# A change to a kernel

A Trainium2 kernel in Tile. Each change is traced through the code before it is run; then its result is given, and at the end why.

## The inputs

From the reference program:

~~~python
D_MODEL = 1024
BATCH = 1
SEQ = 2048
DEPTH = 1
DEC_BATCH = 1
DEC_SEQ = 64
PAST_LEN = 4096
CHUNK = 64
D_MIX = D_MODEL
D_DELTA = D_MIX // 2
D_POOL = D_MIX - D_DELTA
N_DHEADS = 4
HEAD_DIM = D_DELTA // N_DHEADS
D_QKV = 3 * D_DELTA
CONV_W = 4
POOL_WINDOWS = (2, 4, 8, 16)
N_POOL_GROUPS = len(POOL_WINDOWS)
POOL_GROUP = D_POOL // N_POOL_GROUPS
POOL_HIST = max(POOL_WINDOWS) - 1
D_IN = D_QKV + D_DELTA + 2 * N_DHEADS + D_POOL
D_FF = -(-8 * D_MODEL // (3 * 256)) * 256
EPS = 1e-6
kernel_name = "hybrid_gdn_pool_stream_step"
_drawn_inputs = setup_inputs
def setup_inputs(seed: int = 0) -> dict:
    key = jax.random.key(seed)
    ks = jax.random.split(key, 24)
    nrm = lambda k, shape, s: jax.random.normal(k, shape, jnp.float32) * s
    dt = jnp.exp(jax.random.uniform(ks[8], (DEPTH, N_DHEADS), jnp.float32, np.log(1e-3), np.log(0.1)))
    return {
        "x_prompt": nrm(ks[0], (BATCH, SEQ, D_MODEL), 1.0),
        "x_sample": nrm(ks[1], (DEC_BATCH, DEC_SEQ, D_MODEL), 1.0),
        "state_conv": nrm(ks[2], (DEPTH, DEC_BATCH, CONV_W - 1, D_QKV), 1.0),
        "state_delta": nrm(ks[3], (DEPTH, DEC_BATCH, N_DHEADS, HEAD_DIM, HEAD_DIM), 0.3),
        "state_pool": nrm(ks[4], (DEPTH, DEC_BATCH, POOL_HIST, D_POOL), 1.0),
        "norm1_w": 1.0 + nrm(ks[5], (DEPTH, D_MODEL), 0.05),
        "w_in": nrm(ks[6], (DEPTH, D_MODEL, D_IN), D_MODEL ** -0.5),
        "conv_w": nrm(ks[7], (DEPTH, CONV_W, D_QKV), CONV_W ** -0.5),
        "a_log": jnp.log(jax.random.uniform(ks[9], (DEPTH, N_DHEADS), jnp.float32, 1.0, 16.0)),
        "dt_bias": dt + jnp.log(-jnp.expm1(-dt)),
        "onorm_w": 1.0 + nrm(ks[10], (DEPTH, HEAD_DIM), 0.05),
        "pool_w": nrm(ks[11], (DEPTH, N_POOL_GROUPS, POOL_GROUP, POOL_GROUP), POOL_GROUP ** -0.5),
        "pool_scale": 1.0 + nrm(ks[12], (DEPTH, D_POOL), 0.1),
        "w_out": nrm(ks[13], (DEPTH, D_MIX, D_MODEL), D_MIX ** -0.5),
        "norm2_w": 1.0 + nrm(ks[14], (DEPTH, D_MODEL), 0.05),
        "w_gate": nrm(ks[15], (DEPTH, D_MODEL, D_FF), D_MODEL ** -0.5),
        "w_up": nrm(ks[16], (DEPTH, D_MODEL, D_FF), D_MODEL ** -0.5),
        "w_down": nrm(ks[17], (DEPTH, D_FF, D_MODEL), D_FF ** -0.5),
        "normf_w": 1.0 + nrm(ks[18], (D_MODEL,), 0.05),
    }
def setup_inputs(seed=0):
    import zlib
    import numpy as np
    out = dict(_drawn_inputs(seed))
    spreads = {}
    factors = {'onorm_w': 2.68}
    for name, (base, spread) in spreads.items():
        noise = np.random.default_rng([zlib.crc32(name.encode()), seed]).standard_normal(out[name].shape)
        drawn = base * np.exp(spread * noise) if base else spread * noise
        out[name] = __import__('jax').numpy.asarray(drawn.astype(out[name].dtype))
    for name, factor in factors.items():
        out[name] = (out[name] * factor).astype(out[name].dtype)
    return out
~~~

## The kernel

This version passes the check below. Parts that the changes do not touch are left out, as marked.

~~~python
import math
from contextlib import ExitStack
import concourse.bass as bass
import concourse.tile as tile
from concourse import mybir
from concourse._compat import with_exitstack
F16 = mybir.dt.float16
BF16 = mybir.dt.bfloat16
F32 = mybir.dt.float32
F32R = mybir.dt.float32r
AF = mybir.ActivationFunctionType
ALU = mybir.AluOpType
PSUM = bass.MemoryType.PSUM
DRAM = bass.MemoryType.DRAM
P = 128
D = 1024
KT = D // P
SEQ = 2048
DEC = 64
NTOK = SEQ + DEC
C = 128
NF = 22
EPS = 1e-6
NH = 4
WIN = (2, 4, 8, 16)
HP = 15
PB = (384, 512, 384, 384, 384)
NB = tuple(n + (DEC if j == 0 else 0) for j, n in enumerate(PB))
T0 = tuple(sum(NB[:j]) for j in range(len(NB)))
NBLK = len(PB)
MB = max(NB)
SO = PB[0] + 3
PSO = PB[0] + HP
HALF = NTOK // 2
HSUBS = ((0, 352), (352, 352), (704, 352))
LASTSUBS = ((0, 400), (400, 400), (800, 256))
FGROUPS = (4, 4, 4, 4, 3, 3)
OUT_AFTER = 1
@with_exitstack
def hybrid_kernel(ctx, tc, a, o):
    nc = tc.nc
    act = nc.scalar.activation
    tt = nc.vector.tensor_tensor
    ts = nc.vector.tensor_scalar
    stt = nc.vector.scalar_tensor_tensor
    clock = {"pe": 0.0}
    chains = []
    def cost(n, dt):
        clock["pe"] += n * (1.67e-3 if dt == F32 else 0.427e-3) + 0.005
    def mm(out, lhsT, rhs, start, stop):
        nc.tensor.matmul(out, lhsT, rhs, start=start, stop=stop)
        n = 1
        for d in out.shape[1:]:
            n *= d
        cost(n, rhs.dtype)
    def transpose(out, in_, identity):
        nc.tensor.transpose(out, in_, identity)
        cost(out.shape[-1], F16)
    class Chain:
        def __init__(self, gen, after=0.0):
            self.gen, self.at, self.gate, self.done = gen, clock["pe"] + after, None, False
            chains.append(self)
        def step(self):
            try:
                r = next(self.gen)
            except StopIteration:
                self.done = True
                chains.remove(self)
                return
            if callable(r):
                self.gate, r = r, 0.0
            self.at = clock["pe"] + r
        def runnable(self):
            if self.gate is not None and self.gate():
                self.gate = None
            return self.gate is None
    def pump():
        for c in list(chains):
            if c.runnable() and c.at <= clock["pe"]:
                c.step()
    def drain(until=lambda: False):
        while chains and not until():
            c = min((c for c in chains if c.runnable()), key=lambda c: c.at)
            if c.at > clock["pe"]:
                clock["lost"] = clock.get("lost", 0) + c.at - clock["pe"]
                clock["pe"] = c.at
            c.step()
    nc.scalar.preload_act_table_set("natural_log_exp_and_others")
    cpool = ctx.enter_context(tc.tile_pool(name="cpool", bufs=1))
    wpool = ctx.enter_context(tc.tile_pool(name="wpool", bufs=1))
    opool = ctx.enter_context(tc.tile_pool(name="opool", bufs=1))
    dpool = ctx.enter_context(tc.tile_pool(name="dpool", bufs=1, space=DRAM))
    psp = ctx.enter_context(tc.tile_pool(name="psp", bufs=1, space=PSUM))
    p1 = ExitStack()
    bp = p1.enter_context(tc.tile_pool(name="bp", bufs=1))
    cp1 = p1.enter_context(tc.tile_pool(name="cp1", bufs=1))
    gp = p1.enter_context(tc.tile_pool(name="gp", bufs=1))
    x2d = dpool.tile([KT, P, NTOK], F32, tag="x2d", name="x2d")
    def psmm(name):
        return psp.tile([P, 512], F32, tag="mm", name=name, bufs=PSM)
    def psg(name):
        return psp.tile([P, 512], F32, tag="g", name=name, bufs=8 - PSM)
    x0 = [opool.tile([P, 4, NB[0]], F32, tag="op", name=f"x0_{i}", bufs=4) for i in range(2)]
    S0 = (0, NB[0] // 2), (NB[0] // 2, NB[0] // 2)
    for lo, n in S0:
        for i in range(2):
            nc.sync.dma_start(out=x0[i][:, :, lo : lo + n],
                              in_=a["xT"][4 * i : 4 * i + 4, :, lo : lo + n].rearrange("k p t -> p k t"))
    CW = a["consts"].shape[1]
    consts = cp1.tile([P, CW], F32, tag="consts", name="consts")
    ones = cpool.tile([P, P], F32, tag="ones", name="ones")
    nc.vector.memset(ones, 1.0)
    epsc = cpool.tile([P, 1], F32, tag="epsc", name="epsc")
    nc.vector.memset(epsc, EPS)
    onec = cpool.tile([P, 1], F32, tag="onec", name="onec")
    nc.vector.memset(onec, 1.0)
    qsc = cpool.tile([P, 1], F32, tag="qsc", name="qsc")
    nc.vector.memset(qsc, -0.5 * math.log(128.0))
    nw = cpool.tile([P, 3 * KT], F32, tag="nw", name="nw")
    nc.sync.dma_start(out=nw, in_=a["nw"])
    n1w, n2w, nfw = (nw[:, i * KT : (i + 1) * KT] for i in range(3))
    plan = []
    for j in range(NBLK):
        win = [("win", m) for m in range(21)]
        at = 5 + 4 * OUT_AFTER
        plan += win[:at] + ([("wout", m) for m in range(KT)] if j else []) + win[at:]
    plan += [("wout", m) for m in range(KT)] + [("wout3", 0)]
    for hh in range(2):
        f0 = 0
        for gi, G in enumerate(FGROUPS):
            for f in range(f0, f0 + G):
                plan += [("wg", f), ("wu", f)]
            for r in range(len(LASTSUBS) if hh == 1 and gi == len(FGROUPS) - 1 else 1):
                plan += [("wd", m, f0, G) for m in range(KT)]
            f0 += G
    ready = []
    state = {"at": 0}
    def prep():
        key = plan[state["at"]]
        state["at"] += 1
        n = 1024
        raw = wpool.tile([P, 1024], F32, tag="wraw", name=f"wraw{state['at']}", bufs=2)
        dst = raw
        if key[0] == "wout3":
            src = a["wout"][:, :, 3 * P : 4 * P].rearrange("m p c -> p m c")
            dst = raw.rearrange("p (m c) -> p m c", c=P)
        elif key[0] == "wd":
            _, m, f0, G = key
            n = G * P
            dst, src = raw[:, :n], a["wd"][m, :, f0 * P : (f0 + G) * P]
        else:
            src = a[key[0]][key[1]]
        nc.sync.dma_start(out=dst, in_=src)
        hl = wpool.tile([P, 2, 1024], F32R, tag="wsp", name=f"wsp{state['at']}", bufs=2)
        nc.scalar.copy(hl[:, 0, :n], raw[:, :n])
        tt(hl[:, 1, :n], raw[:, :n], hl[:, 0, :n].bitcast(F32), ALU.subtract)
        ready.append((key, hl))
    def weights(*key):
        while state["at"] < len(plan) and len(ready) < AHEAD + 1:
            prep()
        k, hl = ready.pop(0)
        assert k == key, (k, key)
        return hl
    def dense(ps, w, acts, lo, n):
        for i, (k, t) in enumerate(acts):
            ks = slice(k * P, (k + 1) * P)
            for q, (wi, ai) in enumerate(((0, 0), (0, 1), (1, 0))):
                mm(ps[:, :n], w[:, wi, ks], t[:, ai, lo : lo + n],
                   start=(i == 0 and q == 0), stop=(i == len(acts) - 1 and q == 2))
            pump()
    def split(dst, sl, src):
        nc.scalar.copy(dst[:, 0, sl], src)
        tt(dst[:, 1, sl], src, dst[:, 0, sl].bitcast(F32), ALU.subtract)
    class Block:
        def __init__(self, j):
            self.j, self.t0, self.NB, self.PB = j, T0[j], NB[j], PB[j]
            self.dec = j == 0
            self.o = None
            self.nch = self.PB // C
            self.segs = [(0, self.PB, 0)] + ([(self.PB, DEC, SO)] if self.dec else [])
            self.psegs = [(0, self.PB, 0)] + ([(self.PB, DEC, PSO)] if self.dec else [])
            self.YW = SO + DEC if self.dec else self.PB
            self.PW = HP + (PSO + DEC if self.dec else self.PB)
    def stream_x(src, nm, t0, width):
        def get(k, lo, n):
            t = wpool.tile([P, MB], F32, tag="xs", name=f"{nm}{k}_{t0 + lo}", bufs=4)
            nc.sync.dma_start(out=t[:, :n], in_=src[k, :, t0 + lo : t0 + lo + n])
            return t[:, :n]
        return get
    def rstd(tag, r, src, subs, pool, ttag, tbufs, eng):
        for lo, n in subs:
            rs = r[:, lo : lo + n]
            for k in range(KT):
                x = src(k, lo, n)
                if k == 0:
                    act(rs, x, AF.Square)
                else:
                    sq = pool.tile([P, 516], F32, tag=ttag, name=f"sq{k}{tag}{lo}", bufs=tbufs)
                    act(sq[:, :n], x, AF.Square)
                    eng.tensor_tensor(out=rs, in0=rs, in1=sq[:, :n], op=ALU.add)
                yield LAT_STAT
            yield 3 * LAT_STAT
            ps = psg(f"rp{tag}{lo}")
            mm(ps[:, :n], ones, rs, start=True, stop=True)
            act(rs, ps[:, :n], AF.Ln, bias=epsc, scale=1.0 / D)
            act(rs, rs, AF.Exp, scale=-0.5)
    def run(gen):
        for _ in gen:
            pass
    from_x0 = lambda k, lo, n: x0[k // 4][:, k % 4, lo : lo + n]
    def norm_stats(B):
        B.r = gp.tile([P, MB], F32, tag="acc", name=f"acc{B.j}")
        if B.j == 0:
            run(rstd("n1_0", B.r, from_x0, S0, gp, "ext", 4, nc.vector))
        else:
            Chain(rstd(f"n1_{B.j}", B.r, stream_x(a["xT"], "xa", B.t0, B.NB), [(0, B.NB)], gp, "ext", 4, nc.gpsimd))
    def norm_apply(B):
        B.h = [(k, bp.tile([P, 2, MB], F32R, tag=f"h{k}", name=f"h{k}_{B.j}")) for k in range(KT)]
        src = stream_x(a["xT"], "xb", B.t0, B.NB)
        for lo, n in S0 if B.j == 0 else [(0, B.NB)]:
            for k in range(KT):
                t = from_x0(k, lo, n) if B.j == 0 else src(k, lo, n)
                stt(t, t, n1w[:, k : k + 1], B.r[:, lo : lo + n], ALU.mult, ALU.mult)
                split(B.h[k][1], slice(lo, lo + n), t)
    def project(B, m):
        w = weights("win", m)
        ps = psmm(f"pp{B.j}_{m}")
        dense(ps, w, B.h, 0, B.NB)
        return ps
    B = Block(0)
    norm_stats(B)
    nc.sync.dma_start(out=consts, in_=a["consts"])
    norm_apply(B)
    names = {}
    at = 0
    for nm, w in CONSTS:
        names[nm] = consts[:, at : at + w]
        at += w
    assert at == CW
    ident, convw, onw, psc = names["ident"], names["convw"].rearrange("p (m t) -> p m t", t=4), names["onw"], names["psc"]
    pcnt = names["pcnt"].rearrange("p (g t) -> p g t", t=16)
    poolw = names["poolw"].rearrange("p (g t) -> p g t", t=P)
# ... lines 243 to 247 left out
    coef = cp1.tile([64, 1], F32, tag="coef", name="coef")
    act(coef, alog, AF.Exp)
    ts(coef, coef, -1.0, None, ALU.mult)
    sel_f = gp.tile([64, 4, P], F32, tag="w2", name="sel_f", bufs=2)
    nc.sync.dma_start(out=sel_f, in_=a["sel"])
    selp = cp1.tile([64, 4, P], F32R, tag="selp", name="selp")
    nc.vector.tensor_copy(selp, sel_f)
    seln = cp1.tile([64, 4, 1], F32R, tag="seln", name="seln")
    ts(seln, sel_f[:, :, 0:1], -1.0, None, ALU.mult)
    lm_f = gp.tile([P, 8, P], F32, tag="w2", name="lm_f", bufs=2)
    nc.sync.dma_start(out=lm_f, in_=a["lmask"])
    lmask = cp1.tile([P, 7, P], F16, tag="lmask", name="lmask")
    nc.vector.tensor_copy(lmask, lm_f[:, :7])
    negm = cp1.tile([P, 4, P], BF16, tag="negm", name="negm")
    for i in range(4):
        nc.vector.tensor_copy(negm[:, i, :], lm_f[:, 7])
    id16 = cp1.tile([P, P], F16, tag="id16", name="id16")
    nc.vector.tensor_copy(id16, ident)
    idbf = cp1.tile([P, P], BF16, tag="idbf", name="idbf")
    nc.vector.tensor_copy(idbf, ident)
    chist = cp1.tile([P, 12, 3], F32, tag="chist", name="chist")
    nc.vector.memset(chist, 0.0)
    phist = cp1.tile([P, 4, HP], F32, tag="phist", name="phist")
    nc.vector.memset(phist, 0.0)
    Sp = cp1.tile([P, NH, P], F32, tag="Sp", name="Sp")
    nc.vector.memset(Sp, 0.0)
    def bc(t, nch, n):
        return t.unsqueeze(1).to_broadcast([t.shape[0], nch, n])
    class Gdn:
        def __init__(self, tag, B, h, Yqk, Yvz, off, n, nch, c0, S, otok):
            self.tag, self.B, self.h, self.Yqk, self.Yvz = tag, B, h, Yqk, Yvz
            self.off, self.n, self.nch, self.c0, self.S, self.otok = off, n, nch, c0, S, otok
            self.small = "s" if n < C else ""
            self.prior, self.done, self.front_done = None, False, False
            self.W = n * nch
        def gt(self, shape, dt, t, bufs=1):
            return gp.tile(shape, dt, tag=t + self.small, name=f"{t}_{self.tag}", bufs=1 if self.small else bufs)
        def big(self, dt, t, bufs=1):
            return self.gt([P, 1, DEC] if self.small else [P, 4, C], dt, t, bufs)
        def three(self, ps):
            return ps[: self.n, : self.W].rearrange("p (c n) -> p c n", n=self.n)
        def front(self):
            tag, h, n, nch, off, W, c0, B = self.tag, self.h, self.n, self.nch, self.off, self.W, self.c0, self.B
            Yqk, gt, big, three = self.Yqk, self.gt, self.big, self.three
            EC, Ghl = B.EC, B.Ghl
            sl = slice(off, off + W)
            cs = slice(0, nch)
            sq = gt([P, 2, DEC] if self.small else [P, 2, 516], F32, "w2", 2)
            act(sq[:, :, :W], Yqk[:, :, sl], AF.Square)
            yield 1.5
            KQ = self.KQ = gt([P, 1, 2, DEC] if self.small else [P, 4, 2, C], F32, "KQ", 3)
            for i in range(2):
                ps = psg(f"ss{i}_{tag}")
                mm(ps[:, :W], ones, sq[:, i, :W], start=True, stop=True)
                act(sq[:, i, :W], ps[:, :W], AF.Ln, bias=epsc)
                if i == 0:
                    act(sq[:, i, :W], sq[:, i, :W], AF.Exp, scale=-0.5, bias=qsc)
                else:
                    act(sq[:, i, :W], sq[:, i, :W], AF.Exp, scale=-0.5)
                tt(KQ[:, cs, 1 - i, :], Yqk[:, i, sl].rearrange("p (c n) -> p c n", n=n),
                   sq[:, i, :W].rearrange("p (c n) -> p c n", n=n), ALU.mult)
            yield lambda: self.prior is None or self.prior.front_done
            gb = psg(f"gb_{tag}")
            mm(gb[:, :W], selp[:, h, :], Ghl[:, sl], start=True, stop=True)
            EG = self.EG = big(F32, "EG", 2)
            act(EG[:, cs], gb[:, :W].rearrange("p (c n) -> p c n", n=n), AF.Exp)
            dd = psg(f"dd_{tag}")
            mm(dd[:, :W], selp[:, h, :], Ghl[:, sl], start=True, stop=False)
            for c in range(nch):
                mm(dd[:, c * n : (c + 1) * n], Ghl[:, off + c * n : off + c * n + P],
                   seln[:, h, :].to_broadcast([64, n]), start=False, stop=False)
            mm(dd[:, :W], idbf, negm[:, cs, :n], start=False, stop=True)
            Gam = self.QKG = big(F32, "Gam", 2)
            act(Gam[:n, cs], three(dd), AF.Exp)
            U = big(F32, "Gst")
            nc.gpsimd.tensor_tensor(out=U[:n, cs], in0=Gam[:n, cs], in1=bc(ident[:n, :n], nch, n), op=ALU.subtract)
# ... lines 324 to 336 left out
            T = V = None
            nlev = n.bit_length() - 1
            for l in range(nlev):
# ... lines 340 to 365 left out
                T, V = Tn, Vn
                yield LAT_TV
            F = big(F32, "F")
# ... lines 369 to 374 left out
            X = V
            for i in range(2):
# ... lines 377 to 383 left out
                X = Xn
# ... lines 385 to 432 left out
        def all(self):
            yield from self.front()
            self.front_done = True
            if self.prior is not None:
                yield lambda: self.prior.done
            yield from self.seq()
            self.done = True
    def rows(B):
        j, YW, nch = B.j, B.YW, B.nch
        Ghl = B.Ghl = gp.tile([64, 516], F32R, tag="Ghl", name=f"Ghl{j}", bufs=2)
        EC = B.EC = gp.tile([P, 5, 12], F32, tag="EC", name=f"EC{j}", bufs=2)
        nB = B.nB = gp.tile([P, 5, 4], F32, tag="nB", name=f"nB{j}", bufs=2)
        xr = gp.tile([64, 516], F32, tag="w2", name=f"xr{j}", bufs=2)
        er = gp.tile([64, 516], F32, tag="w2", name=f"er{j}", bufs=2)
# ... lines 447 to 449 left out
        for b, n, dst in B.segs:
# ... lines 451 to 456 left out
        Rt = gp.tile([96, 516], F32, tag="w2", name=f"Rt{j}", bufs=2)
# ... lines 458 to 463 left out
        for c, (lo, n) in enumerate(chunks):
# ... lines 465 to 467 left out
        for c, (lo, n) in enumerate(chunks):
# ... lines 469 to 477 left out
    def head_project(B, h):
# ... lines 479 to 481 left out
        Yqk = gp.tile([P, 2, 516], F32, tag="Yqk", name=f"Yqk{j}_{h}")
        Yvz = gp.tile([P, 2, 516], F32, tag="Yvz", name=f"Yvz{j}_{h}", bufs=2)
# ... lines 484 to 486 left out
        for i in range(3):
            m = 4 * i + h
            ext = gp.tile([P, 528], F32, tag="ext", name=f"ext{j}_{m}", bufs=4)
# ... lines 490 to 496 left out
            if B.dec:
                nc.sync.dma_start(out=o["csamp"][m], in_=ext[:, SO + DEC : SO + DEC + 3])
            ts(Yi[i][:, :YW], ext[:, 0:YW], convw[:, m, 0:1], None, ALU.mult)
            for t in range(1, 4):
                stt(Yi[i][:, :YW], ext[:, t : t + YW], convw[:, m, t : t + 1], Yi[i][:, :YW], ALU.mult, ALU.add)
        pp = project(B, 4 + 4 * h)
        for b, n, dst in B.segs:
            nc.scalar.copy(Yi[3][:, dst : dst + n], pp[:, b : b + n])
        for nm, Yt in (("a", Yqk), ("b", Yvz)):
            E = gp.tile([P, 2, 516], F32, tag="w2", name=f"E{nm}{B.j}_{h}", bufs=2)
            act(E[:, :, :YW], Yt[:, :, :YW], AF.Exp, scale=-1.0)
            act(E[:, :, :YW], E[:, :, :YW], AF.Ln, bias=onec)
            act(E[:, :, :YW], E[:, :, :YW], AF.Exp, scale=-1.0)
            tt(Yt[:, :, :YW], Yt[:, :, :YW], E[:, :, :YW], ALU.mult)
        out = [Gdn(f"p{j}_{h}", B, h, Yqk, Yvz, 0, C, B.nch, 0, Sp, 0)]
        if B.dec:
            out.append(Gdn(f"s{j}_{h}", B, h, Yqk, Yvz, SO, DEC, 1, B.nch, Ss, B.PB))
        return out
    def pool_group(B, g, pp):
        j, PW, win = B.j, B.PW, WIN[g]
        pe = gp.tile([P, 528], F32, tag="ext", name=f"pe{j}_{g}", bufs=4)
        nc.gpsimd.tensor_copy(pe[:, 0:HP], phist[:, g, :])
        if B.dec:
            nc.gpsimd.tensor_copy(pe[:, PSO : PSO + HP], sphist[:, g, :])
        for b, n, dst in B.psegs:
            nc.scalar.copy(pe[:, HP + dst : HP + dst + n], pp[:, b : b + n])
        nc.gpsimd.tensor_copy(phist[:, g, :], pe[:, B.PB : B.PB + HP])
        if B.dec:
            nc.sync.dma_start(out=o["psamp"][g], in_=pe[:, PSO + DEC : PSO + DEC + HP])
        cur, step = pe, 1
        while step < win:
            nx = gp.tile([P, 528], F32, tag="pw", name=f"pw{j}_{g}_{step}", bufs=2)
            lo = 2 * step - 1
            nc.gpsimd.tensor_tensor(out=nx[:, lo:PW], in0=cur[:, lo:PW], in1=cur[:, lo - step : PW - step],
                                    op=ALU.add)
            cur, step = nx, 2 * step
        dd = gp.tile([P, 528], F32, tag="pw", name=f"pd{j}_{g}", bufs=2)
        stt(dd[:, HP:PW], cur[:, HP:PW], 1.0 / win, pe[:, HP:PW], ALU.mult, ALU.subtract)
        if j == 0:
            tt(dd[:, HP : HP + 16], cur[:, HP : HP + 16], pcnt[:, g, :], ALU.mult)
            tt(dd[:, HP : HP + 16], dd[:, HP : HP + 16], pe[:, HP : HP + 16], ALU.subtract)
        yield 8.0
        yield lambda: B.o is not None
        for s0, sn, dst in B.psegs:
            ps = psg(f"pq{j}_{g}_{s0}")
            mm(ps[:, :sn], poolw[:, g, :], dd[:, HP + dst : HP + dst + sn], start=True, stop=True)
            ot = B.o[4 + g]
            act(ot[:, 0, s0 : s0 + sn], ps[:, :sn], AF.Copy, scale=psc[:, g : g + 1])
            stt(ot[:, 1, s0 : s0 + sn], ps[:, :sn], psc[:, g : g + 1],
                ot[:, 0, s0 : s0 + sn].bitcast(F32), ALU.mult, ALU.subtract)
    def new_o(B):
        pair = [opool.tile([P, 2, 2, MB], F32R, tag="op", name=f"op{k}_{B.j}", bufs=4) for k in range(4)]
        B.o = [pair[k // 2][:, k % 2] for k in range(KT)]
    def out_proj(B):
        src = stream_x(a["xT"], "xc", B.t0, B.NB)
        for m in range(KT):
            x = src(m, 0, B.NB)
            w = weights("wout", m)
            ps = psmm(f"pz{B.j}_{m}")
            dense(ps, w, list(enumerate(B.o)), 0, B.NB)
            tt(x, ps[:, : B.NB], x, ALU.add)
            nc.sync.dma_start(out=x2d[m, :, B.t0 : B.t0 + B.NB], in_=x)
    def stats2(hh):
        r = cpool.tile([P, HALF], F32, tag="r", name=f"r{hh}")
        src = stream_x(x2d, "xd", HALF * hh, HALF)
        return r, src
    heads = []
    prev = None
    last = {"": None, "s": None}
    for j in range(NBLK):
        rows(B)
        nxt = Block(j + 1) if j + 1 < NBLK else None
        B.heads = []
        if prev is None:
            new_o(B)
        for h in range(NH):
            heads.append(head_project(B, h))
            for g in heads[-1]:
                g.prior, last[g.small] = last[g.small], g
                B.heads.append(g)
                Chain(g.all(), LAT_SILU)
            if h == OUT_AFTER and prev is not None:
                drain(lambda: all(g.done for g in prev.heads) and all(c.done for c in prev.pools))
                out_proj(prev)
                new_o(B)
            if h == 1 and nxt is not None:
                norm_stats(nxt)
            if h == 1 and nxt is None:
                r, src = stats2(0)
                Chain(rstd("n2_0", r, src, HSUBS, gp, "ext", 4, nc.gpsimd))
        B.pools = []
        for g in range(4):
            pp = project(B, 17 + g)
            B.pools.append(Chain(pool_group(B, g, pp)))
        if nxt is not None:
            norm_apply(nxt)
        prev, B = B, (nxt if nxt is not None else B)
    drain(lambda: all(g.done for g in B.heads[:3]) and all(c.done for c in B.pools))
    part = []
    first = [(k, B.o[k]) for k in (4, 5, 6, 7, 0, 1, 2)]
    src = stream_x(a["xT"], "xc", B.t0, B.NB)
    for m in range(KT):
        x = src(m, 0, B.NB)
        w = weights("wout", m)
        ps = psmm(f"pz{B.j}_{m}")
        dense(ps, w, first, 0, B.NB)
        t = bp.tile([P, 2 * MB], F32, tag=f"h{m}", name=f"part{m}")
        tt(t[:, : B.NB], ps[:, : B.NB], x, ALU.add)
        part.append(t)
    drain()
    w = weights("wout3", 0)
    for m in range(KT):
        ps = psmm(f"py{B.j}_{m}")
        dense(ps, w[:, :, m * P : (m + 1) * P], [(0, B.o[3])], 0, B.NB)
        tt(part[m][:, : B.NB], ps[:, : B.NB], part[m][:, : B.NB], ALU.add)
        nc.sync.dma_start(out=x2d[m, :, B.t0 : B.t0 + B.NB], in_=part[m][:, : B.NB])
    nc.sync.dma_start(out=o["cprompt"].rearrange("m p t -> p m t"), in_=chist)
    nc.sync.dma_start(out=o["pprompt"].rearrange("m p t -> p m t"), in_=phist)
    nc.sync.dma_start(out=o["dprompt"].rearrange("h k v -> k h v"), in_=Sp)
    nc.sync.dma_start(out=o["dsamp"].rearrange("h k v -> k h v"), in_=Ss)
    p1.close()
    f2 = ctx.enter_context(tc.tile_pool(name="f2", bufs=1))
    def new_y(hh):
        y = [f2.tile([P, HALF], F32, tag=f"y{k}", name=f"y{k}_{hh}") for k in range(KT)]
        for k in range(KT):
            nc.sync.dma_start(out=y[k], in_=x2d[k, :, hh * HALF : (hh + 1) * HALF])
        return y
    def apply2(hh, r):
        hk = [f2.tile([P, 2, HALF], F32R, tag=f"hk{k}", name=f"hk{k}_{hh}") for k in range(KT)]
        src = stream_x(x2d, "xe", HALF * hh, HALF)
        for lo, n in HSUBS:
            for k in range(KT):
                t = src(k, lo, n)
                stt(t, t, n2w[:, k : k + 1], r[:, lo : lo + n], ALU.mult, ALU.mult)
                split(hk[k], slice(lo, lo + n), t)
        return hk
    hk = apply2(0, r)
    y = new_y(0)
    from_y = lambda k, lo, n: y[k][:, lo : lo + n]
    for hh in range(2):
        acts = list(enumerate(hk))
        f0 = 0
        for gi, G in enumerate(FGROUPS):
            h3 = []
            for f in range(f0, f0 + G):
                wg, wu = weights("wg", f), weights("wu", f)
                if f % 3 == 2:
                    ht = f2.tile([P, 2, HALF], F32R, tag="h3x", name=f"h3_{hh}_{f}", bufs=2)
                else:
                    ht = opool.tile([P, 2, HALF], F32R, tag="op", name=f"h3_{hh}_{f}", bufs=4)
                h3.append((f - f0, ht))
                for lo, n in HSUBS:
                    pg = psg(f"pg{hh}_{f}_{lo}")
                    dense(pg, wg, acts, lo, n)
                    pu = psg(f"pu{hh}_{f}_{lo}")
                    dense(pu, wu, acts, lo, n)
                    t = f2.tile([P, 516], F32, tag="t", name=f"sg{hh}_{f}_{lo}", bufs=3)
                    act(t[:, :n], pg[:, :n], AF.Exp, scale=-1.0)
                    act(t[:, :n], t[:, :n], AF.Ln, bias=onec)
                    act(t[:, :n], t[:, :n], AF.Exp, scale=-1.0)
                    tt(t[:, :n], t[:, :n], pg[:, :n], ALU.mult)
                    tt(t[:, :n], t[:, :n], pu[:, :n], ALU.mult)
                    split(ht, slice(lo, lo + n), t[:, :n])
            lastg = gi == len(FGROUPS) - 1
            if hh == 0 and gi == 3:
                r, src = stats2(1)
                Chain(rstd("n2_1", r, src, HSUBS, f2, "t", 3, nc.gpsimd))
            final = hh == 1 and lastg
            if hh == 0 and lastg:
                drain()
                hk = apply2(1, r)
            for ss in [[s] for s in LASTSUBS] if final else [HSUBS]:
                for m in range(KT):
                    w = weights("wd", m, f0, G)
                    for lo, n in ss:
                        pd = psmm(f"pd{hh}_{gi}_{m}_{lo}")
                        dense(pd, w, h3, lo, n)
                        tt(y[m][:, lo : lo + n], y[m][:, lo : lo + n], pd[:, :n], ALU.add)
            f0 += G
        rf = cpool.tile([P, HALF], F32, tag="r", name=f"rf{hh}")
        for lo, n in LASTSUBS if hh == 1 else HSUBS:
            run(rstd(f"nf_{hh}", rf, from_y, [(lo, n)], f2, "t", 3, nc.gpsimd))
            for k in range(KT):
                stt(y[k][:, lo : lo + n], y[k][:, lo : lo + n], nfw[:, k : k + 1], rf[:, lo : lo + n], ALU.mult, ALU.mult)
                nc.sync.dma_start(out=o["yT"][k, :, hh * HALF + lo : hh * HALF + lo + n], in_=y[k][:, lo : lo + n])
        if hh == 0:
            y = new_y(1)
TCKW = {}
AHEAD = 3
PSM = 2
LAT_A = 1.4
LAT_D = 1.3
LAT_F = 1.5
LAT_TV = 2.0
LAT_SILU = 7.0
LAT_STAT = 1.0
CONSTS = (("ident", 128), ("convw", 48), ("onw", 1), ("psc", 4), ("pcnt", 64), ("poolw", 512), ("sgn", 1),
          ("dtb", 1), ("alog", 1), ("scanm", 512), ("sel12", 12), ("sconv", 36), ("spool", 60), ("sdelta", 512))
def _layout(inp):
    import numpy as np
    g = {k: np.asarray(v) for k, v in inp.items()}
    f32 = np.float32
    r = {}
    xp, xs = g["x_prompt"][0], g["x_sample"][0]
    xa = np.concatenate([xp[: PB[0]], xs, xp[PB[0] :]], axis=0)
    r["xT"] = xa.T.reshape(KT, P, NTOK)
    col = lambda w: w.reshape(-1, P).T
    r["nw"] = np.concatenate([col(g["norm1_w"][0]), col(g["norm2_w"][0]), col(g["normf_w"])], axis=1)
    w = g["w_in"][0]
    def tiles(w):
        K, M = w.shape
        return w.reshape(K // P, P, M // P, P).transpose(2, 1, 0, 3).reshape(M // P, P, K)
    ab = np.zeros((D, P), f32)
    ab[:, 0:4] = w[:, 2048:2052]
    ab[:, 32:36] = w[:, 2052:2056]
    cols = [ab]
    for h in range(NH):
        for i in range(4):
            cols.append(w[:, (4 * i + h) * P : (4 * i + h + 1) * P])
    cols.append(w[:, 2056:])
    r["win"] = tiles(np.concatenate(cols, axis=1))
    r["wout"] = tiles(g["w_out"][0])
    r["wg"], r["wu"] = tiles(g["w_gate"][0]), tiles(g["w_up"][0])
    r["wd"] = tiles(g["w_down"][0])
    c = {}
    c["convw"] = g["conv_w"][0].reshape(4, 12, P).transpose(2, 1, 0)
# ... lines 723 to 731 left out
    c["sdelta"] = g["state_delta"][0, 0].transpose(1, 0, 2)
    c["sgn"] = np.ones((P, 1), f32)
    c["sgn"][32:] = -1.0
    c["ident"] = np.eye(P, dtype=f32)
# ... lines 736 to 756 left out
    z = np.zeros((P, 4, 16), f32)
    for gi, win in enumerate(WIN):
        z[:, gi, :] = 1.0 / np.minimum(win, np.arange(16) + 1)
    c["pcnt"] = z
    r["consts"] = np.concatenate([c[nm].reshape(P, w).astype(f32) for nm, w in CONSTS], axis=1)
    return {k: np.ascontiguousarray(v) for k, v in r.items()}
_OUTS = {
    "yT": (KT, P, NTOK),
    "cprompt": (12, P, 3), "dprompt": (4, P, P), "pprompt": (4, P, HP),
    "csamp": (12, P, 3), "dsamp": (4, P, P), "psamp": (4, P, HP),
}
def kernel(**inputs):
    import numpy as np
    import concourse.bacc as bacc
    from concourse.bass_utils import run_bass_kernel_spmd as run
    nc = bacc.Bacc("TRN2", target_bir_lowering=False, num_devices=1)
    lay = _layout(inputs)
    arrays, a, o = {}, {}, {}
    for name, v in lay.items():
        arrays[f"in_{name}_dram"] = v
        a[name] = nc.dram_tensor(f"in_{name}_dram", v.shape, mybir.dt.from_np(v.dtype), kind="ExternalInput").ap()
    for name, shape in _OUTS.items():
        o[name] = nc.dram_tensor(f"out_{name}_dram", shape, F32, kind="ExternalOutput").ap()
    with tile.TileContext(nc) as tc:
        hybrid_kernel(tc, a, o)
    res = run(nc, [arrays], core_ids=[0]).results[0]
    got = {name: res[f"out_{name}_dram"] for name in _OUTS}
    ya = got["yT"].reshape(D, NTOK).T
# ... lines 785 to 790 left out
~~~

## The check

Each version is built for the chip and then run in the instruction-level simulator with its race detector on. The run must end, and the outputs must be finite and agree with the reference within bounds. A version can fail by a data race, a semaphore race, a deadlock, NaN or inf, wrong values, a read of memory that it has not written, or a refusal by the build. The simulator fills memory that was never written with NaN and refuses most reads of bytes that still belong to an earlier tile. Tile gives a tile its slot at its first write; tiles of one tag take their slots in the order in which the code first writes them, while other ready work may be reordered; a deadlock over slots is found when the kernel is built.

## Change 1, to the kernel above

~~~diff
--- before.py
+++ after.py
@@ -32,7 +32,7 @@
 SO = PB[0] + 3
 PSO = PB[0] + HP
 HALF = NTOK // 2
-HSUBS = ((0, 352), (352, 352), (704, 352))
+HSUBS = ((0, 512), (512, 272), (784, 272))
 LASTSUBS = ((0, 400), (400, 400), (800, 256))
 FGROUPS = (4, 4, 4, 4, 3, 3)
 OUT_AFTER = 1
@@ -70,6 +70,8 @@
             if callable(r):
                 self.gate, r = r, 0.0
             self.at = clock["pe"] + r
+        def wait(self):
+            drain(lambda: self.done)
         def runnable(self):
             if self.gate is not None and self.gate():
                 self.gate = None
@@ -91,8 +93,8 @@
     opool = ctx.enter_context(tc.tile_pool(name="opool", bufs=1))
     dpool = ctx.enter_context(tc.tile_pool(name="dpool", bufs=1, space=DRAM))
     psp = ctx.enter_context(tc.tile_pool(name="psp", bufs=1, space=PSUM))
+    bp = ctx.enter_context(tc.tile_pool(name="bp", bufs=1))
     p1 = ExitStack()
-    bp = p1.enter_context(tc.tile_pool(name="bp", bufs=1))
     cp1 = p1.enter_context(tc.tile_pool(name="cp1", bufs=1))
     gp = p1.enter_context(tc.tile_pool(name="gp", bufs=1))
     x2d = dpool.tile([KT, P, NTOK], F32, tag="x2d", name="x2d")
@@ -131,7 +133,7 @@
             for f in range(f0, f0 + G):
                 plan += [("wg", f), ("wu", f)]
             for r in range(len(LASTSUBS) if hh == 1 and gi == len(FGROUPS) - 1 else 1):
-                plan += [("wd", m, f0, G) for m in range(KT)]
+                plan += [("wd", m, f0, G) for m in range(0, KT, 2)]
             f0 += G
     ready = []
     state = {"at": 0}
@@ -146,8 +148,9 @@
             dst = raw.rearrange("p (m c) -> p m c", c=P)
         elif key[0] == "wd":
             _, m, f0, G = key
-            n = G * P
-            dst, src = raw[:, :n], a["wd"][m, :, f0 * P : (f0 + G) * P]
+            n = 2 * G * P
+            dst = raw[:, :n].rearrange("p (m c) -> p m c", m=2)
+            src = a["wd"][m : m + 2, :, f0 * P : (f0 + G) * P].rearrange("m p c -> p m c")
         else:
             src = a[key[0]][key[1]]
         nc.sync.dma_start(out=dst, in_=src)
@@ -155,9 +158,11 @@
         nc.scalar.copy(hl[:, 0, :n], raw[:, :n])
         tt(hl[:, 1, :n], raw[:, :n], hl[:, 0, :n].bitcast(F32), ALU.subtract)
         ready.append((key, hl))
-    def weights(*key):
+    def weights_ahead():
         while state["at"] < len(plan) and len(ready) < AHEAD + 1:
             prep()
+    def weights(*key):
+        weights_ahead()
         k, hl = ready.pop(0)
         assert k == key, (k, key)
         return hl
@@ -187,6 +192,17 @@
             nc.sync.dma_start(out=t[:, :n], in_=src[k, :, t0 + lo : t0 + lo + n])
             return t[:, :n]
         return get
+    def rstd_pe(tag, r, src, subs, pool, ttag, tbufs):
+        for lo, n in subs:
+            rs = r[:, lo : lo + n]
+            ps = psg(f"rp{tag}{lo}")
+            for k in range(KT):
+                sq = pool.tile([P, 516], F32, tag=ttag, name=f"sq{k}{tag}{lo}", bufs=tbufs)
+                act(sq[:, :n], src(k, lo, n), AF.Square)
+                mm(ps[:, :n], ones, sq[:, :n], start=k == 0, stop=k == KT - 1)
+            act(rs, ps[:, :n], AF.Ln, bias=epsc, scale=1.0 / D)
+            act(rs, rs, AF.Exp, scale=-0.5)
+            yield (lo, n)
     def rstd(tag, r, src, subs, pool, ttag, tbufs, eng):
         for lo, n in subs:
             rs = r[:, lo : lo + n]
@@ -211,13 +227,13 @@
     def norm_stats(B):
         B.r = gp.tile([P, MB], F32, tag="acc", name=f"acc{B.j}")
         if B.j == 0:
-            run(rstd("n1_0", B.r, from_x0, S0, gp, "ext", 4, nc.vector))
+            B.stats = rstd_pe("n1_0", B.r, from_x0, S0, gp, "ext", 4)
         else:
             Chain(rstd(f"n1_{B.j}", B.r, stream_x(a["xT"], "xa", B.t0, B.NB), [(0, B.NB)], gp, "ext", 4, nc.gpsimd))
     def norm_apply(B):
         B.h = [(k, bp.tile([P, 2, MB], F32R, tag=f"h{k}", name=f"h{k}_{B.j}")) for k in range(KT)]
         src = stream_x(a["xT"], "xb", B.t0, B.NB)
-        for lo, n in S0 if B.j == 0 else [(0, B.NB)]:
+        for lo, n in B.stats if B.j == 0 else [(0, B.NB)]:
             for k in range(KT):
                 t = from_x0(k, lo, n) if B.j == 0 else src(k, lo, n)
                 stt(t, t, n1w[:, k : k + 1], B.r[:, lo : lo + n], ALU.mult, ALU.mult)
@@ -225,12 +241,17 @@
     def project(B, m):
         w = weights("win", m)
         ps = psmm(f"pp{B.j}_{m}")
-        dense(ps, w, B.h, 0, B.NB)
+        if B.j == 0 and m == 0:
+            for lo, n in S0:
+                dense(ps[:, lo : lo + n], w, B.h, lo, n)
+        else:
+            dense(ps, w, B.h, 0, B.NB)
         return ps
     B = Block(0)
     norm_stats(B)
+    norm_apply(B)
+    weights_ahead()
     nc.sync.dma_start(out=consts, in_=a["consts"])
-    norm_apply(B)
     names = {}
     at = 0
     for nm, w in CONSTS:
@@ -583,7 +604,7 @@
                 norm_stats(nxt)
             if h == 1 and nxt is None:
                 r, src = stats2(0)
-                Chain(rstd("n2_0", r, src, HSUBS, gp, "ext", 4, nc.gpsimd))
+                stats0 = Chain(rstd("n2_0", r, src, HSUBS, gp, "ext", 4, nc.gpsimd))
         B.pools = []
         for g in range(4):
             pp = project(B, 17 + g)
@@ -591,8 +612,24 @@
         if nxt is not None:
             norm_apply(nxt)
         prev, B = B, (nxt if nxt is not None else B)
+    def apply2(hh, r, si, acts, off):
+        src = stream_x(x2d, f"xe{hh}_", HALF * hh, HALF)
+        lo, n = HSUBS[si]
+        for k in range(KT):
+            t = src(k, lo, n)
+            stt(t, t, n2w[:, k : k + 1], r[:, lo : lo + n], ALU.mult, ALU.mult)
+            split(acts[k][1], slice(off, off + n), t)
+            yield LAT_APPLY
+    def new_hk0(hh):
+        return [(k, bp.tile([P, 2, MB], F32R, tag=f"h{k}", name=f"hk{k}_{hh}")) for k in range(KT)]
+    hk0 = new_hk0(0)
+    stats0.wait()
+    Chain(apply2(0, r, 0, hk0, 0))
     drain(lambda: all(g.done for g in B.heads[:3]) and all(c.done for c in B.pools))
-    part = []
+    Ya = gp.tile([P, 2, 516], F32, tag="Yqk", name="part_a")
+    Yb = gp.tile([P, 2, 516], F32, tag="Yvz", name="part_b", bufs=2)
+    part = [Ya[:, 0], Ya[:, 1], Yb[:, 0], Yb[:, 1]]
+    part += [gp.tile([P, 528], F32, tag="ext", name=f"part{m}", bufs=4) for m in range(4)]
     first = [(k, B.o[k]) for k in (4, 5, 6, 7, 0, 1, 2)]
     src = stream_x(a["xT"], "xc", B.t0, B.NB)
     for m in range(KT):
@@ -600,9 +637,7 @@
         w = weights("wout", m)
         ps = psmm(f"pz{B.j}_{m}")
         dense(ps, w, first, 0, B.NB)
-        t = bp.tile([P, 2 * MB], F32, tag=f"h{m}", name=f"part{m}")
-        tt(t[:, : B.NB], ps[:, : B.NB], x, ALU.add)
-        part.append(t)
+        tt(part[m][:, : B.NB], ps[:, : B.NB], x, ALU.add)
     drain()
     w = weights("wout3", 0)
     for m in range(KT):
@@ -621,23 +656,34 @@
         for k in range(KT):
             nc.sync.dma_start(out=y[k], in_=x2d[k, :, hh * HALF : (hh + 1) * HALF])
         return y
-    def apply2(hh, r):
-        hk = [f2.tile([P, 2, HALF], F32R, tag=f"hk{k}", name=f"hk{k}_{hh}") for k in range(KT)]
-        src = stream_x(x2d, "xe", HALF * hh, HALF)
-        for lo, n in HSUBS:
-            for k in range(KT):
-                t = src(k, lo, n)
-                stt(t, t, n2w[:, k : k + 1], r[:, lo : lo + n], ALU.mult, ALU.mult)
-                split(hk[k], slice(lo, lo + n), t)
-        return hk
-    hk = apply2(0, r)
+    def new_hk1(hh):
+        return [(k, f2.tile([P, 2, HALF - HSUBS[0][1]], F32R, tag=f"hk{k}", name=f"hl{k}_{hh}")) for k in range(KT)]
+    def apply_all(hh, r, acts, which):
+        for si in which:
+            hk, off = acts[si]
+            yield from apply2(hh, r, si, hk, off)
+    def sub_acts(h0, h1):
+        return [(h0, 0)] + [(h1, lo - HSUBS[0][1]) for lo, n in HSUBS[1:]]
+    def final_norm(hh, y, lo, n, fast=False):
+        rf = f2.tile([P, 512], F32, tag="rf", name=f"rf{hh}_{lo}", bufs=2)
+        from_y = lambda k, b, m: y[k][:, lo : lo + n]
+        if fast:
+            run(rstd_pe(f"nf{hh}_{lo}_", rf, from_y, [(0, n)], f2, "t", TB))
+        else:
+            yield from rstd(f"nf{hh}_{lo}_", rf, from_y, [(0, n)], f2, "t", TB, nc.gpsimd)
+        for k in range(KT):
+            sl = slice(lo, lo + n)
+            stt(y[k][:, sl], y[k][:, sl], nfw[:, k : k + 1], rf[:, :n], ALU.mult, ALU.mult)
+            nc.sync.dma_start(out=o["yT"][k, :, hh * HALF + lo : hh * HALF + lo + n], in_=y[k][:, sl])
+            yield LAT_STAT
+    acts = sub_acts(hk0, new_hk1(0))
+    run(apply_all(0, r, acts, (1, 2)))
     y = new_y(0)
-    from_y = lambda k, lo, n: y[k][:, lo : lo + n]
     for hh in range(2):
-        acts = list(enumerate(hk))
         f0 = 0
         for gi, G in enumerate(FGROUPS):
             h3 = []
+            lastg = gi == len(FGROUPS) - 1
             for f in range(f0, f0 + G):
                 wg, wu = weights("wg", f), weights("wu", f)
                 if f % 3 == 2:
@@ -645,42 +691,44 @@
                 else:
                     ht = opool.tile([P, 2, HALF], F32R, tag="op", name=f"h3_{hh}_{f}", bufs=4)
                 h3.append((f - f0, ht))
-                for lo, n in HSUBS:
+                for (lo, n), (hk, off) in zip(HSUBS, acts):
                     pg = psg(f"pg{hh}_{f}_{lo}")
-                    dense(pg, wg, acts, lo, n)
+                    dense(pg, wg, hk, off, n)
                     pu = psg(f"pu{hh}_{f}_{lo}")
-                    dense(pu, wu, acts, lo, n)
-                    t = f2.tile([P, 516], F32, tag="t", name=f"sg{hh}_{f}_{lo}", bufs=3)
+                    dense(pu, wu, hk, off, n)
+                    t = f2.tile([P, 516], F32, tag="t", name=f"sg{hh}_{f}_{lo}", bufs=TB)
                     act(t[:, :n], pg[:, :n], AF.Exp, scale=-1.0)
                     act(t[:, :n], t[:, :n], AF.Ln, bias=onec)
                     act(t[:, :n], t[:, :n], AF.Exp, scale=-1.0)
                     tt(t[:, :n], t[:, :n], pg[:, :n], ALU.mult)
                     tt(t[:, :n], t[:, :n], pu[:, :n], ALU.mult)
                     split(ht, slice(lo, lo + n), t[:, :n])
-            lastg = gi == len(FGROUPS) - 1
             if hh == 0 and gi == 3:
                 r, src = stats2(1)
-                Chain(rstd("n2_1", r, src, HSUBS, f2, "t", 3, nc.gpsimd))
+                Chain(rstd("n2_1", r, src, HSUBS, f2, "t", TB, nc.gpsimd))
+            if hh == 1 and gi == 0:
+                drain()
+                y = new_y(1)
             final = hh == 1 and lastg
             if hh == 0 and lastg:
                 drain()
-                hk = apply2(1, r)
+                acts = sub_acts(new_hk0(1), new_hk1(1))
+                fill = Chain(apply_all(1, r, acts, (0, 1, 2)))
             for ss in [[s] for s in LASTSUBS] if final else [HSUBS]:
                 for m in range(KT):
-                    w = weights("wd", m, f0, G)
+                    if m % 2 == 0:
+                        w = weights("wd", m, f0, G)
                     for lo, n in ss:
                         pd = psmm(f"pd{hh}_{gi}_{m}_{lo}")
-                        dense(pd, w, h3, lo, n)
+                        dense(pd, w[:, :, m % 2 * G * P :], h3, lo, n)
                         tt(y[m][:, lo : lo + n], y[m][:, lo : lo + n], pd[:, :n], ALU.add)
+                if final:
+                    Chain(final_norm(hh, y, *ss[0], fast=ss[0] == LASTSUBS[-1]))
             f0 += G
-        rf = cpool.tile([P, HALF], F32, tag="r", name=f"rf{hh}")
-        for lo, n in LASTSUBS if hh == 1 else HSUBS:
-            run(rstd(f"nf_{hh}", rf, from_y, [(lo, n)], f2, "t", 3, nc.gpsimd))
-            for k in range(KT):
-                stt(y[k][:, lo : lo + n], y[k][:, lo : lo + n], nfw[:, k : k + 1], rf[:, lo : lo + n], ALU.mult, ALU.mult)
-                nc.sync.dma_start(out=o["yT"][k, :, hh * HALF + lo : hh * HALF + lo + n], in_=y[k][:, lo : lo + n])
         if hh == 0:
-            y = new_y(1)
+            fill.wait()
+            fins = [Chain(final_norm(hh, y, lo, n)) for lo, n in HSUBS]
+    drain()
 TCKW = {}
 AHEAD = 3
 PSM = 2
@@ -690,6 +738,8 @@
 LAT_TV = 2.0
 LAT_SILU = 7.0
 LAT_STAT = 1.0
+LAT_APPLY = 1.2
+TB = 4
 CONSTS = (("ident", 128), ("convw", 48), ("onw", 1), ("psc", 4), ("pcnt", 64), ("poolw", 512), ("sgn", 1),
           ("dtb", 1), ("alog", 1), ("scanm", 512), ("sel12", 12), ("sconv", 36), ("spool", 60), ("sdelta", 512))
 def _layout(inp):
~~~

### Trace

1. Hunks in order.
- `HSUBS` becomes (0,512), (512,272), (784,272); touches PSUM widths, tags "xs", "t", "ext", and `r`.
- `Chain.wait` added; trace-time only.
- Pool `bp` moves from `p1` to `ctx`, so tags h0..h7 live through phase 2.
- `plan`: "wd" keys for even m only.
- `prep`: "wd" loads two m per tile, `n = 2 * G * P`; tags "wraw", "wsp".
- `weights_ahead` split out.
- `rstd_pe` added: ScalarE squares, ones-matmuls accumulated in one "g" bank.
- `norm_stats`/`norm_apply` for block 0 use it; tag "ext".
- `project(0,0)` writes one "mm" bank in two halves.
- The `consts` DMA moves after `norm_apply` and `weights_ahead()`.
- `stats0` is named.
- `apply2` becomes a generator; `hk0` on tags h{k}; `part` moves to tags "Yqk", "Yvz", "ext".
- `new_hk1`, `apply_all`, `sub_acts`, `final_norm` (tag "rf"); `new_y(1)` moves; `TB = 4`, `LAT_APPLY`.

2. Sizes. `NB` = (448, 512, 384, 384, 384), `MB` = 512, `HALF` = 1056, `S0` = (0,224), (224,224). 512+272+272 = 1056. Width 512 fits a PSUM tile, `xs` [P,512], `hk0` [P,2,512], `rf` [P,512] and `sq` [P,516]. `new_hk1` is 544 wide; `sub_acts` gives offsets 0 and 272, ending at 544.

3. Paired "wd". G=4 gives n=1024, filling `raw`; G=3 gives 768. At G=3, m=1, the slice starts at 384 and `ks` reaches 384+3·128 = 768, the last written column. At G=4, m=7, key m=6 is used from 512 to 1024. `weights` is called at m=0,2,4,6 once per `ss`, three times in the final group, as `plan` lists. The `assert` holds.

4. Split accumulation in `project(0,0)`. Does the second `start=True` spoil the first half? The Trainium skill, "PSUM — Partial Sum Buffer", states that a first matmul clears the written-bits of the bank but not the data, and warns about two groups open at once. Columns 0..223 finish all 24 matmuls before columns 224..447 start, and matmuls complete in program order. Only one group is open at a time.

5. `rstd_pe`. Eight fp32 matmuls per sub, `start=k == 0`, each bank its own tile. `rs` is written by `Ln` before `norm_apply` reads `B.r[:, lo : lo + n]`, since the `yield` follows. Squares read columns of `x0` not yet overwritten by the in-place `stt`. `consts` is first read after its DMA is traced.

6. `weights_ahead()` early. Four `wsp` tiles on two slots: the third waits for `project(0,0)`, which needs `B.h`, traced earlier. `consts` queues behind raw 4 at worst; raw 4 needs raw 2's slot, freed by the writes to `wsp` 2, which has a free slot. No cycle.

7. `hk0` against block 4. At j=4 the names `prev` and `B` both hold block 4. `B.h` is last read by `project(B, 20)`, traced before `new_hk0(0)`, so the h{k} slots free. `apply2(0, r, 0, ...)` reads `x2d` tokens 0..511, written by `out_proj` of blocks 0 and 1. `stats0.wait()` precedes it, so `r` is fully traced. The chain is finished by the bare `drain()` before `p1.close()`.

8. `part` on "ext": m=4..7 take four slots at once. Other "ext" users are `stats0` (done) and `pe` of the pools, done by `drain(lambda: all(g.done for g in B.heads[:3]) and all(c.done for c in B.pools))`. All four slots can free.

9. `Ya` on "Yqk", one slot, held by `Yqk4_3`. The printed `front` reads `Yqk` only in `act(sq..., Yqk[:, :, sl], AF.Square)` and, after `yield 1.5`, the `tt(KQ...)`. Is that second step traced before `tt(part[0]...)`? Head 3's chain starts at `LAT_SILU` = 7.0. Four pool projections follow, each 24 matmuls of 384·0.427e-3+0.005 = 0.169, 4.06 apiece and 16.2 in all, with `pump()` every three matmuls. Both steps fall due by about 9. The release of `Yqk4_3` therefore depends on work traced earlier.

10. `Yb` on "Yvz", two slots, held by `Yvz4_2` and `Yvz4_3`. Head 2 is done by the drain, so one slot frees and `Yb` takes it at m=2. Head 3 keeps the other. The reads of `self.Yvz`, and any later use of `self.Yqk`, are in left-out lines of `front` and `seq`; nothing is assumed about them. `part[m][:, :384]` is written for all eight m before the "wout3" loop reads it.

11. "xs", four slots: the `apply2` chain and the "xc" stream interleave. Each `apply2` tile is written and consumed inside one step; the "xc" tile is consumed right after its `dense`. The weight prefetch waits only on the current and next `dense`, neither of which needs an "xs" tile.

12. Tag "r", one slot. `r0` is last read by `run(apply_all(0, r, acts, (1, 2)))`; `r1` is written from gi=3. The old `rf{hh}` tiles on "r" go away, and with them the wait on that slot. `drain()` at hh=0, lastg completes the stats before `fill` reads `r1`. `fill` writes the h{k} and hk{k} slots after the last gate/up matmul of half 0 (f=21) is traced. `fill.wait()` comes before any matmul of half 1. Sub 2 of half 1 reads tokens 1840..2111, stored before `p1.close()`.

13. `fins`: three chains, "rf" with two slots. All are created at one clock value and yield the same delays, so each `pump()` steps them in list order. Step 1: chains 0 and 1 write their `rf`; chain 2 writes `rf0_784` with `act(rs, x, AF.Square)`, which has no slot. Can the slot free? `rf0_0` releases after its eight `stt`, which need chain 0's squares k=1..7. Those write `sq` tiles on tag "t".

14. Tag "t" in step 2 onward: first writes in code order are sq1 of chains 0, 1, 2, then sq2 of chains 0, 1, 2. It holds its slot until then. The same is true of sq2, sq3 and sq4 of chain 2. After step 5 all four "t" slots are held by chain 2. sq5 of chain 0 comes next in tag order and gets no slot; it cannot be written ahead of chain 2's tiles, since tiles of one tag are first written in code order.

15. The cycle: `rf0_784` waits for `rf0_0` or `rf0_512` to release; both need their sq5..sq7; those need a "t" slot; the four slots wait for `rf0_784`. The interleave is fixed: half 1's first `dense` pumps step all three chains together, and `drain()` picks the smallest `at`, which also rotates. Nothing runs chain 0 to its end first.

16. Remaining places. `new_y(1)` follows `drain()` at gi=0, so `y0` readers are traced first. The final chains are spaced by 8 `dense` of 9 matmuls, about 12.7 for n=400 and 8.2 for n=256, against a chain length near 19; chain 0 has ended before the fast one starts. Space in `f2` per partition: y 33792, hk 34816, h3x 16896, t 8320, rf 4096, plus `bp` 32768 = 130688 bytes, against 124512 before; growth is about 6 KiB, and phase 1 loses nothing and gains nothing.

17. Weighing. Indices, PSUM groups and first reads close. The `part` reuse closes on the printed lines. The "rf"/"t" cycle of steps 13 to 15 holds on every schedule and should be reported at build. A space refusal is possible but unsupported by the sums. The forecast is a deadlock over slots.

Verdict before the run: it deadlocks (chance of passing: 7 in 100).

### Result

The version deadlocked.

~~~text
DeadlockException: Deadlock detected!
Tile y0_1_19595 (needed by I-19603, InstDMACopy from kernel.py::657) is waiting for a slot of tag 'y0' of pool 'f2' (bufs=1); all of that tag's slots are held by y0_0_12385.
Tile y1_1_19596 (needed by I-19604, InstDMACopy from kernel.py::657) is waiting for a slot of tag 'y1' of pool 'f2' (bufs=1); all of that tag's slots are held by y1_0_12386.
Tile y2_1_19597 (needed by I-19605, InstDMACopy from kernel.py::657) is waiting for a slot of tag 'y2' of pool 'f2' (bufs=1); all of that tag's slots are held by y2_0_12387.
Tile y3_1_19598 (needed by I-19606, InstDMACopy from kernel.py::657) is waiting for a slot of tag 'y3' of pool 'f2' (bufs=1); all of that tag's slots are held by y3_0_12388.
Tile y4_1_19599 (needed by I-19607, InstDMACopy from kernel.py::657) is waiting for a slot of tag 'y4' of pool 'f2' (bufs=1); all of that tag's slots are held by y4_0_12389.
Tile y5_1_19600 (needed by I-19608, InstDMACopy from kernel.py::657) is waiting for a slot of tag 'y5' of pool 'f2' (bufs=1); all of that tag's slots are held by y5_0_12390.
Tile y6_1_19601 (needed by I-19609, InstDMACopy from kernel.py::657) is waiting for a slot of tag 'y6' of pool 'f2' (bufs=1); all of that tag's slots are held by y6_0_12391.
Tile y7_1_19602 (needed by I-19610, InstDMACopy from kernel.py::657) is waiting for a slot of tag 'y7' of pool 'f2' (bufs=1); all of that tag's slots are held by y7_0_12392.
Tile rf0_784_18745 (needed by I-18746, InstActivation from kernel.py::212) is waiting for a slot of tag 'rf' of pool 'f2' (bufs=2); all of that tag's slots are held by rf0_0_18741, rf0_512_18743.
Tile sq5nf0_0_0_18814 (needed by I-18815, InstActivation from kernel.py::215) is waiting for a slot of tag 't' of pool 'f2' (bufs=4); all of that tag's slots are held by sq1nf0_784_0_18759, sq2nf0_784_0_18774, sq3nf0_784_0_18789, sq4nf0_784_0_18805.
[cut]
~~~

## Trying a fix

Steps 13 to 15 found this cycle: `rf0_784` lacks a slot behind `rf0_0` and `rf0_512`, and `sq5nf0_0_0` waits on "t", held by sq1 to sq4 of `nf0_784`. The waits of `y0_1` to `y7_1` follow; the message is cut. A third "rf" slot breaks it.

~~~diff
--- before.py
+++ after.py
@@ -666,5 +666,5 @@
         return [(h0, 0)] + [(h1, lo - HSUBS[0][1]) for lo, n in HSUBS[1:]]
     def final_norm(hh, y, lo, n, fast=False):
-        rf = f2.tile([P, 512], F32, tag="rf", name=f"rf{hh}_{lo}", bufs=2)
+        rf = f2.tile([P, 512], F32, tag="rf", name=f"rf{hh}_{lo}", bufs=3)
         from_y = lambda k, b, m: y[k][:, lo : lo + n]
         if fast:
~~~

Each of the three `fins` chains gets its own "rf" slot, so every square on "t" can be consumed and the rotation advances. `drain()` ends them before the final chains need slots. The cost is 2048 bytes per partition: `f2` and `bp` reach 132736, and with `wpool`, `opool` and `cpool` about 204200 of about 212,800. The waits on y0 to y7 show that phase 1 scheduled. The main remaining risk is a value or race fault that the build failure hid. Chance of passing: 87 in 100.

The patched version passed the check.

The run confirms that a third "rf" slot clears the cycle and that the 2048 bytes per partition fit; the patched version was not run on a chip. The patch cures the fault for the check. It adds no order and keeps the three norm chains interleaved, giving up only that space. Another place to mend is the `fins` line: one chain could take the three subs in turn, with two slots.

## Why change 1 failed

The deciding rule comes from the check: a slot is given at the first write, and tiles of one tag are first written in code order, so `sq5nf0_0_0` cannot be written ahead of the squares of `nf0_784` that come before it on "t". Before the change, `run(rstd(...))` took each sub to its end, into slices of one `rf` tile, so within a half no sub's squares could wait behind another sub's result tile.

On a chip. The build stops while the instructions are being ordered, so no program exists and nothing reaches a chip.

The trace in hindsight. The trace's forecast was right, by the real cause; steps 13 to 15 decided it. Step 8's list of "ext" users is incomplete: `head_project` also writes tiles of that tag. It is a plain function whose reads of them are traced before `part`, so the step's conclusion stands. Steps 9 and 10 rested partly on left-out lines of `front` and `seq`. The patched version keeps that `part` reuse and adds to the space summed in step 16, and it passes, which settles both doubts for this check.

To carry over. When a change starts several generator chains that interleave and each holds a tile of one tag for its whole life, compare the number of chains with that tag's `bufs`. If a chain lacks a slot, check whether its scratch tiles can fill a second tag that the slot holders still need.
